# Bidirectional gated linear attention and RG-LRU block with feed-forward layer

A Trainium2 kernel in Tile, and a series of changes to it. Each change is traced through the code, then its result is given.

The kernel normalises 512 tokens, transposes them into the split pair `actH` and `actL`, and then walks one flat list of `items`, each a weight block with matmuls and optional `pre` and `post` work. For each item the main loop issues `it.pre`, `it.mm`, one `pop()` that takes at most one step from each of two queues, the split and load of later weights, and `it.post`. The weights go through three-slot rings `raw`, `whi` and `wlo`, and each product with them is three matmuls on high and low parts. PSUM is eight tags `b0` to `b7` of one slot each, and most work tags also have one slot. A new tile of such a tag takes the slot at its first write, after all accesses to the previous tile are done, so the order of issue on each engine decides whether the slot can become free.

## The inputs

The reference program's inputs, by name, type and shape:

~~~text
x_prompt: float32 [1, 256, 2048]
x_sample: float32 [1, 256, 2048]
norm_mix_pre: float32 [1, 2048]
w_in: float32 [1, 2048, 5152]
rg_conv_w: float32 [1, 4, 1024]
rg_conv_b: float32 [1, 1024]
rg_a_w_fwd: float32 [1, 4, 256, 256]
rg_a_b_fwd: float32 [1, 1024]
rg_i_w_fwd: float32 [1, 4, 256, 256]
rg_i_b_fwd: float32 [1, 1024]
rg_lambda_fwd: float32 [1, 1024]
rg_a_w_bwd: float32 [1, 4, 256, 256]
rg_a_b_bwd: float32 [1, 1024]
rg_i_w_bwd: float32 [1, 4, 256, 256]
rg_i_b_bwd: float32 [1, 1024]
rg_lambda_bwd: float32 [1, 1024]
gla_gk_w_fwd: float32 [1, 16, 512]
gla_gk_b_fwd: float32 [1, 512]
gla_gk_w_bwd: float32 [1, 16, 512]
gla_gk_b_bwd: float32 [1, 512]
gla_norm: float32 [1, 256]
w_out: float32 [1, 2048, 2048]
norm_mix_post: float32 [1, 2048]
norm_ffn_pre: float32 [1, 2048]
w_up: float32 [1, 2048, 8192]
w_down: float32 [1, 8192, 2048]
norm_ffn_post: float32 [1, 2048]
~~~

## The kernel

This version passes the check below.

~~~python
from collections import deque
from contextlib import ExitStack
import concourse.bass as bass
import concourse.tile as tile
from concourse import mybir
from concourse._compat import with_exitstack
from concourse.masks import make_identity
F32 = mybir.dt.float32
F32R = mybir.dt.float32r
I32 = mybir.dt.int32
AF = mybir.ActivationFunctionType
ALU = mybir.AluOpType
PSUM = bass.MemoryType.PSUM
DRAM = bass.MemoryType.DRAM
P = 128
D = 2048
KD = D // P
TOK = 512
SEQ = 256
NT = TOK // P
H = 4
DK = 128
DV = 256
CH = 64
RANK = 16
FF = 4 * D
NG = 8
GF = FF // P // NG
EPS = 1e-6
VC = 352
C_CONVW = 0
C_CONVB = 32
C_AF, C_IF, C_AB, C_IB = 40, 48, 56, 64
C_LAM = 72
C_GKF, C_GKB = 88, 92
C_GN = 96
NVEC = 98
class Item:
    def __init__(self, src, n, mm, pre=None, post=None):
        self.src, self.n, self.mm, self.pre, self.post = src, n, mm, pre, post
@with_exitstack
def hymba_kernel(ctx: ExitStack, tc: tile.TileContext, x, wz, wv, wg, wo, wu, wd, vec, gkw, nw, out):
    nc = tc.nc
    act, dve, pe, pool = nc.scalar, nc.vector, nc.tensor, nc.gpsimd
    const = ctx.enter_context(tc.tile_pool(name="const", bufs=1))
    ring = ctx.enter_context(tc.tile_pool(name="ring", bufs=3))
    actp = ctx.enter_context(tc.tile_pool(name="actp", bufs=1))
    mrp = ctx.enter_context(tc.tile_pool(name="mrp", bufs=1))
    psp = ctx.enter_context(tc.tile_pool(name="psp", bufs=1, space=PSUM))
    drp = ctx.enter_context(tc.tile_pool(name="drp", bufs=1, space=DRAM))
    ctx.enter_context(tc.manual_schedule())
    def bank(i):
        return psp.tile([P, 512], F32, tag=f"b{i}", name=f"b{i}")
    items = []
    raws, splits = {}, {}
    state = {"dma": 0, "split": 0}
    def issue_dma(upto):
        while state["dma"] <= upto and state["dma"] < len(items):
            i = state["dma"]
            r = ring.tile([P, 1024], F32, tag="raw", name="raw")
            nc.sync.dma_start(out=r[:, :items[i].n], in_=items[i].src)
            raws[i] = r
            state["dma"] += 1
    def issue_split(upto):
        while state["split"] <= upto and state["split"] < len(items):
            i = state["split"]
            n = items[i].n
            r = raws.pop(i)
            hi = ring.tile([P, 1024], F32R, tag="whi", name="whi")
            lo = ring.tile([P, 1024], F32R, tag="wlo", name="wlo")
            act.copy(hi[:, :n], r[:, :n])
            dve.tensor_tensor(out=lo[:, :n], in0=r[:, :n], in1=hi[:, :n].bitcast(F32), op=ALU.subtract)
            splits[i] = (hi, lo)
            state["split"] += 1
    queues = [deque(), deque()]
    def pop():
        for q in queues:
            if q:
                q.popleft()()
    vecs = const.tile([P, NVEC], F32, name="vecs")
    gkw_sb = const.tile([48, 512], F32, name="gkw_sb")
    ident = const.tile([P, P], F32, name="ident")
    ones = const.tile([P, P], F32, name="ones")
    maskf = const.tile([P, P], I32, name="maskf")
    maskb = const.tile([P, P], I32, name="maskb")
    smask = const.tile([P, 520], F32, name="smask")
    nsp = const.tile([P, 32], F32, name="nsp")
    lrT = const.tile([48, TOK], F32, name="lrT")
    stat = const.tile([P, 48], F32, name="stat")
    half = const.tile([P, 1], F32, name="half")
    mr = mrp.tile([P, KD, TOK], F32, tag="mr", name="mr")
    def mr_row(t):
        return mr[:, 4 * t:4 * t + 4, :].rearrange("p a b -> p (a b)")
    for t in range(NT):
        nc.sync.dma_start(out=mr_row(t), in_=x[t * P:(t + 1) * P, :])
    actH = actp.tile([P, KD, TOK], F32R, tag="actH", name="actH")
    actL = actp.tile([P, KD, TOK], F32R, tag="actL", name="actL")
    def table(name):
        if state.get("table") != name:
            act.preload_act_table_set(name)
            state["table"] = name
    def rstd_of(dst, src, n):
        pool.tensor_scalar(out=dst, in0=src, scalar1=1.0 / n, scalar2=EPS, op0=ALU.mult, op1=ALU.add)
        pool.tensor_tensor(out=dst, in0=dst, in1=half, op=ALU.pow)
    def split_T(h, t, j, b):
        ps = bank(b)
        for i in range(4):
            k = 4 * j + i
            pe.transpose(out=ps[:, i * P:(i + 1) * P], in_=h[:, k * P:(k + 1) * P], identity=ident)
        v = ps.rearrange("p (a b) -> p a b", b=P)
        hi = actH[:, 4 * j:4 * j + 4, t * P:(t + 1) * P]
        lo = actL[:, 4 * j:4 * j + 4, t * P:(t + 1) * P]
        act.copy(hi, v)
        dve.tensor_tensor(out=lo, in0=v, in1=hi.bitcast(F32), op=ALU.subtract)
    p1 = {}
    vs = {}
    def triple(ps, a, b, first, last):
        (ah, al), (bh, bl) = a, b
        pe.matmul(ps, lhsT=ah, rhs=bh, start=first, stop=False)
        pe.matmul(ps, lhsT=ah, rhs=bl, start=False, stop=False)
        pe.matmul(ps, lhsT=al, rhs=bh, start=False, stop=last)
    def v_mm(c, kp):
        def mm(hi, lo):
            if kp == 0:
                p1["vps"] = [bank(4 * ((c + 1) % 2) + t) for t in range(NT)]
            for t in range(NT):
                ps = p1["vps"][t]
                for kk in range(2):
                    k = 2 * kp + kk
                    sl = slice(t * P, (t + 1) * P)
                    triple(ps[:, :VC], (actH[:, k, sl], actL[:, k, sl]),
                           (hi[:, kk * VC:(kk + 1) * VC], lo[:, kk * VC:(kk + 1) * VC]),
                           kp == 0 and kk == 0, kp == 7 and kk == 1)
        return mm
    def v_post(c):
        def post():
            v = p1["v"]
            for t in range(NT):
                ps = p1["vps"][t]
                if c == 0:
                    dve.tensor_copy(p1["lr"][:, t, :], ps[:, 0:48])
                    act.copy(v[:, t, 0:16], ps[:, 16:32])
                    act.copy(v[:, t, 16:VC - 32], ps[:, 48:VC])
                else:
                    o = c * VC - 32
                    (act.copy if t % 2 else dve.tensor_copy)(v[:, t, o:o + VC], ps[:, :VC])
            if c == 0:
                queues[0].append(lambda: None)
                queues[0].append(lr_transpose)
                queues[0].append(lr_evac)
        return post
    def lr_transpose():
        p1["lrps"] = bank(4)
        for t in range(NT):
            pe.transpose(out=p1["lrps"][:48, t * P:(t + 1) * P], in_=p1["lr"][:, t, :], identity=ident)
    def lr_evac():
        act.copy(lrT, p1["lrps"][:48, :])
    for c in range(3):
        for kp in range(8):
            items.append(Item(wv[c, kp], 2 * VC, v_mm(c, kp), None, v_post(c) if kp == 7 else None))
    items[0].pre = lambda: open_p1()
    rot = {"n": 0}
    MAINB = [0, 1, 6, 7]
    def main_bank():
        b = bank(MAINB[rot["n"] % 4])
        rot["n"] += 1
        return b
    def zT_items(f, evac):
        st = {}
        def mk(hf):
            def mm(hi, lo):
                if hf == 0:
                    st["ps"] = main_bank()
                for kk in range(8):
                    k = 8 * hf + kk
                    sl = slice(kk * P, (kk + 1) * P)
                    triple(st["ps"], (hi[:, sl], lo[:, sl]), (actH[:, k, :], actL[:, k, :]), k == 0, k == 15)
            return mm
        items.append(Item(wz[f, 0], 1024, mk(0)))
        items.append(Item(wz[f, 1], 1024, mk(1), None, lambda: evac(st["ps"])))
        return items[-1]
    def wk(tag, dt=F32, shape=(P, TOK)):
        return p1["pool"].tile(list(shape), dt, tag=tag, name=tag)
    gd = {}
    def q_evac(h):
        def f(ps):
            q = wk("q")
            act.activation(q, ps, AF.Copy, scale=DK ** -0.5)
            gd["q", h] = q
        return f
    def k_evac(h):
        def f(ps):
            k = wk("k")
            dve.tensor_copy(k, ps)
            gd["k", h] = k
            steps = gla_steps(h)
            queues[0].extend(steps)
        return f
    def rev(t, lo, hi):
        return t[:, lo:hi][:, ::-1]
    def gla_steps(h):
        s = {}
        mA = mr[:, 8 + 2 * h, :]
        mB = mr[:, 9 + 2 * h, :]
        hv = slice(h * DV, (h + 1) * DV)
        v = p1["v"]
        def lg(d, b):
            ps = bank(b)
            pe.matmul(ps, lhsT=gkw_sb[32 * d:32 * d + RANK, h * DK:(h + 1) * DK],
                      rhs=lrT[32 * d:32 * d + RANK, :], start=True, stop=True)
            s["lg", d] = ps
        tmp = {}
        def dec_a():
            table("exp_and_others")
            for d in range(2):
                ps = s["lg", d]
                bias = vecs[:, (C_GKF, C_GKB)[d] + h:(C_GKF, C_GKB)[d] + h + 1]
                tmp[d] = (wk("t1"), wk("t2")) if d == 0 else (mA, mB)
                m, e = tmp[d]
                act.activation(e, ps, AF.Abs, bias=bias)
                act.activation(e, e, AF.Exp, scale=-1.0)
                dve.tensor_scalar(out=m, in0=ps, scalar1=bias, scalar2=0.0, op0=ALU.add, op1=ALU.min)
        def dec_b():
            table("natural_log")
            for d in range(2):
                m, e = tmp[d]
                act.activation(e, e, AF.Ln, bias=1.0)
                dve.tensor_tensor(out=m, in0=m, in1=e, op=ALU.subtract)
                if d == 0:
                    dve.tensor_tensor_scan(out=e, data0=smask[:, 0:TOK], data1=m, initial=0.0,
                                           op0=ALU.mult, op1=ALU.add)
                else:
                    dve.tensor_tensor_scan(out=rev(e, 0, TOK), data0=rev(smask, 1, TOK + 1), data1=rev(m, 0, TOK),
                                           initial=0.0, op0=ALU.mult, op1=ALU.add)
                c3 = e.rearrange("p (c i) -> p c i", i=CH)
                last = c3[:, :, CH - 1:CH] if d == 0 else c3[:, :, 0:1]
                dve.tensor_tensor(out=m.rearrange("p (c i) -> p c i", i=CH), in0=last.to_broadcast([P, 8, CH]),
                                  in1=c3, op=ALU.subtract)
        def dec_c():
            table("exp_and_others")
            for d in range(2):
                m, e = tmp[d]
                c3 = e.rearrange("p (c i) -> p c i", i=CH)
                last = c3[:, :, CH - 1:CH] if d == 0 else c3[:, :, 0:1]
                qe, ke, ks = wk(f"qe{d}"), wk(f"ke{d}"), wk(f"ks{d}")
                dec = p1["dec"].tile([P, 8], F32, tag=f"dec{d}", name=f"dec{d}")
                act.activation(qe, e, AF.Exp, scale=1.0 / 16)
                act.activation(ke, e, AF.Exp, scale=-1.0 / 16)
                act.activation(ks, m, AF.Exp, scale=1.0 / 16)
                act.activation(dec, last.rearrange("p a b -> p (a b)"), AF.Exp, scale=1.0 / 16)
                q, k = gd["q", h], gd["k", h]
                dve.tensor_tensor(out=qe, in0=qe, in1=q, op=ALU.mult)
                dve.tensor_tensor(out=ke, in0=ke, in1=k, op=ALU.mult)
                dve.tensor_tensor(out=ks, in0=ks, in1=k, op=ALU.mult)
                s["qe", d], s["ke", d], s["ks", d], s["dec", d] = qe, ke, ks, dec
        def attn(d, b):
            ps = bank(b)
            for t in range(NT):
                sl = slice(t * P, (t + 1) * P)
                pe.matmul(ps[:, sl], lhsT=s["ke", d][:, sl], rhs=s["qe", d][:, sl], start=True, stop=True)
            s["at", d] = ps
        def select(d):
            dst = (mA, mB)[d]
            pool.memset(dst, 0.0)
            m = (maskf, maskb)[d]
            for t in range(NT):
                sl = slice(t * P, (t + 1) * P)
                dve.copy_predicated(out=dst[:, sl], mask=m, data=s["at", d][:, sl])
            if d == 1:
                dve.tensor_tensor(out=mA, in0=mA, in1=mB, op=ALU.add)
        def ksT(d, b):
            ps = bank(b)
            for t in range(NT):
                sl = slice(t * P, (t + 1) * P)
                pe.transpose(out=ps[:, sl], in_=s["ks", d][:, sl], identity=ident)
            s["ktps", d] = ps
        def ksT_evac(d):
            kt = wk(f"ke{d}")
            act.copy(kt, s["ktps", d])
            s["kt", d] = kt
        def kv(d, c, b):
            ps = bank(b)
            r0 = (c % 2) * CH
            for sq in range(2):
                t = 2 * sq + c // 2
                pe.matmul(ps[:, sq * DV:(sq + 1) * DV], lhsT=s["kt", d][r0:r0 + CH, t * P:(t + 1) * P],
                          rhs=v[r0:r0 + CH, t, hv], start=True, stop=True)
            s["kv", d, c] = ps
        order = {0: [0, 1, 2], 1: [3, 2, 1]}
        home = {(0, 0): "ks0", (0, 1): "t1", (0, 2): "t2", (1, 0): "ks1", (1, 1): "t3", (1, 2): None}
        def state_up(d, n):
            c = order[d][n]
            nxt = c + 1 if d == 0 else c - 1
            tg = home[d, n]
            S = mB if tg is None else wk(tg)
            ps = s["kv", d, c]
            if n == 0:
                dve.tensor_copy(S, ps)
            else:
                prev = s["S", d, c]
                for sq in range(2):
                    sl = slice(sq * DV, (sq + 1) * DV)
                    dve.scalar_tensor_tensor(out=S[:, sl], in0=prev[:, sl],
                                             scalar=s["dec", d][:, 4 * sq + c:4 * sq + c + 1],
                                             in1=ps[:, sl], op0=ALU.mult, op1=ALU.add)
            s["S", d, nxt] = S
        def o_intra(m, b):
            ps = bank(b)
            s["o", m] = ps
            vv = slice(h * DV + m * P, h * DV + (m + 1) * P)
            for t in range(NT):
                sl = slice(t * P, (t + 1) * P)
                pe.matmul(ps[:, sl], lhsT=v[:, t, vv], rhs=mA[:, sl], start=(t == 0), stop=False)
        def o_inter(d, m):
            ps = s["o", m]
            cs = (1, 2, 3) if d == 0 else (0, 1, 2)
            for c in cs:
                for sq in range(2):
                    o = sq * DV + m * P
                    sl = slice(sq * SEQ + c * CH, sq * SEQ + (c + 1) * CH)
                    pe.matmul(ps[:, sl], lhsT=s["S", d, c][:, o:o + P], rhs=s["qe", d][:, sl],
                              start=False, stop=(d == 1 and c == cs[-1] and sq == 1))
        def s0():
            lg(0, 3)
            lg(1, 4)
        def s4():
            attn(0, 2)
            attn(1, 3)
            ksT(0, 4)
            ksT(1, 5)
        def s5():
            ksT_evac(0)
            ksT_evac(1)
            select(0)
            select(1)
            kv(0, 0, 4)
            kv(0, 1, 5)
            kv(0, 2, 2)
            kv(1, 3, 3)
        def s6():
            for n in range(3):
                state_up(0, n)
            state_up(1, 0)
            kv(1, 2, 4)
            kv(1, 1, 5)
            for m in range(2):
                o_intra(m, 2 + m)
                o_inter(0, m)
        def s7():
            state_up(1, 1)
            state_up(1, 2)
            for m in range(2):
                o_inter(1, m)
        def s8():
            for m in range(2):
                dst = (mA, mB)[m]
                act.copy(dst, s["o", m])
                sq = wk(f"ke{m}")
                act.activation(sq, s["o", m], AF.Square)
                s["sq", m] = sq
        def s8b():
            ps = bank(2)
            for m in range(2):
                pe.matmul(ps, lhsT=ones, rhs=s["sq", m], start=(m == 0), stop=(m == 1))
            s["ss"] = ps
        def s9():
            r = wk("rs")
            table("sqrt_and_others")
            act.activation(r, s["ss"], AF.Sqrt, scale=1.0 / DV, bias=stat[:, 47:48])
            dve.reciprocal(out=r, in_=r)
            for m in range(2):
                dst = (mA, mB)[m]
                dve.scalar_tensor_tensor(out=dst, in0=dst, scalar=vecs[:, C_GN + m:C_GN + m + 1], in1=r,
                                         op0=ALU.mult, op1=ALU.mult)
            gd["done", h] = True
        return [s0, dec_a, dec_b, dec_c, s4, s5, s6, s7, s8, s8b, s9]
    rg = {}
    def rx_evac(ft):
        n, m = divmod(ft, 2)
        def f(ps):
            xp = p1["xp"]
            act.copy(xp[:, :, 2:2 + SEQ], ps.rearrange("p (s t) -> p s t", s=2))
            xc = wk(f"xc{m}")
            x3 = xc.rearrange("p (s t) -> p s t", s=2)
            dve.tensor_scalar(out=x3, in0=xp[:, :, 0:SEQ], scalar1=vecs[:, C_CONVW + ft:C_CONVW + ft + 1],
                              scalar2=vecs[:, C_CONVB + ft:C_CONVB + ft + 1], op0=ALU.mult, op1=ALU.add)
            for j in range(1, 4):
                c = C_CONVW + 8 * j + ft
                dve.scalar_tensor_tensor(out=x3, in0=xp[:, :, j:j + SEQ], scalar=vecs[:, c:c + 1], in1=x3,
                                         op0=ALU.mult, op1=ALU.add)
            if m == 0:
                rg["xch"] = wk("xch", F32R, (P, 2, TOK))
                rg["xcl"] = wk("xcl", F32R, (P, 2, TOK))
            act.copy(rg["xch"][:, m, :], xc)
            dve.tensor_tensor(out=rg["xcl"][:, m, :], in0=xc, in1=rg["xch"][:, m, :].bitcast(F32), op=ALU.subtract)
            rg["xc", m] = xc
        return f
    def gate_item(ft):
        n, m = divmod(ft, 2)
        s = {}
        cols = (C_AF, C_IF, C_AB, C_IB)
        def mm(hi, lo):
            for g in range(4):
                ps = main_bank()
                for kt in range(2):
                    sl = slice((2 * g + kt) * P, (2 * g + kt + 1) * P)
                    triple(ps, (hi[:, sl], lo[:, sl]), (rg["xch"][:, kt, :], rg["xcl"][:, kt, :]), kt == 0, kt == 1)
                s["ps", g] = ps
        def post():
            table("sigmoid_and_others")
            for g in range(4):
                o = wk(f"g{g}")
                act.activation(o, s["ps", g], AF.Sigmoid, bias=vecs[:, cols[g] + ft:cols[g] + ft + 1])
                s["g", g] = o
            s["T", 0], s["T", 1] = mr[:, ft, :], wk("T")
            for d in range(2):
                act.activation(s["T", d], s["g", 2 * d], AF.Tanh, scale=nsp[:, 16 + 8 * d + ft:17 + 8 * d + ft])
            queues[1].extend([r1, lambda: r2(0), lambda: r2(1)])
        def r1():
            table("exp_and_others")
            for d in range(2):
                act.activation(s["g", 2 * d], s["g", 2 * d], AF.Exp, scale=nsp[:, 8 * d + ft:8 * d + ft + 1])
            table("sqrt_and_others")
            for d in range(2):
                act.activation(s["T", d], s["T", d], AF.Sqrt)
            xc = rg["xc", m]
            for d in range(2):
                dve.tensor_tensor(out=s["g", 2 * d + 1], in0=s["g", 2 * d + 1], in1=xc, op=ALU.mult)
        def r2(d):
            a, i, T = s["g", 2 * d], s["g", 2 * d + 1], s["T", d]
            dve.scalar_tensor_tensor(out=T, in0=a, scalar=1.0, in1=T, op0=ALU.add, op1=ALU.mult)
            dve.tensor_tensor(out=i, in0=i, in1=T, op=ALU.mult)
            for sq in range(2):
                lo, hi = sq * SEQ, (sq + 1) * SEQ
                w = (lambda t: t[:, lo:hi]) if d == 0 else (lambda t: rev(t, lo, hi))
                dve.tensor_tensor_scan(out=w(T), data0=w(a), data1=w(i), initial=0.0, op0=ALU.mult, op1=ALU.add)
            if d == 1:
                dve.tensor_tensor(out=mr[:, ft, :], in0=s["T", 0], in1=s["T", 1], op=ALU.add)
                rg["done", ft] = True
        items.append(Item(wg[ft], 1024, mm, None, post))
    def g_evac(j):
        def f(ps):
            assert gd.get(("done", j // 2))
            t = wk("rs")
            table("sigmoid_and_others")
            act.activation(t, ps, AF.Sigmoid)
            dve.tensor_tensor(out=t, in0=t, in1=ps, op=ALU.mult)
            dve.tensor_tensor(out=mr[:, 8 + j, :], in0=mr[:, 8 + j, :], in1=t, op=ALU.mult)
        return f
    def gate_evac(j):
        def f(ps):
            assert rg.get(("done", j))
            t, u = wk("k"), wk("q")
            table("sigmoid_and_others")
            act.activation(t, ps, AF.Square)
            dve.tensor_scalar(out=t, in0=t, scalar1=0.044715, scalar2=1.0, op0=ALU.mult, op1=ALU.add)
            dve.tensor_tensor(out=t, in0=t, in1=ps, op=ALU.mult)
            act.activation(u, t, AF.Tanh, scale=0.7978845608028654)
            dve.scalar_tensor_tensor(out=u, in0=u, scalar=1.0, in1=ps, op0=ALU.add, op1=ALU.mult)
            dve.scalar_tensor_tensor(out=mr[:, j, :], in0=mr[:, j, :], scalar=0.5, in1=u, op0=ALU.mult, op1=ALU.mult)
        return f
    for n in range(4):
        zT_items(n, q_evac(n))
        if n:
            gate_item(2 * n - 2)
        zT_items(4 + n, k_evac(n))
        if n:
            gate_item(2 * n - 1)
        zT_items(8 + 2 * n, rx_evac(2 * n))
        zT_items(9 + 2 * n, rx_evac(2 * n + 1))
    for j in range(8):
        zT_items(24 + j, g_evac(j))
        if j < 2:
            gate_item(6 + j)
    for j in range(8):
        last_g1 = zT_items(16 + j, gate_evac(j))
    def open_p1():
        st = ExitStack()
        p1["stack"] = st
        p1["pool"] = st.enter_context(tc.tile_pool(name="p1", bufs=1))
        p1["dec"] = st.enter_context(tc.tile_pool(name="decp", bufs=1))
        p1["v"] = wk("v", F32, (P, NT, H * DV))
        p1["lr"] = wk("lr", F32, (P, NT, 48))
        p1["xp"] = wk("xp", F32, (P, 2, SEQ + 3))
        pool.memset(p1["xp"][:, :, 0:2], 0.0)
        pool.memset(p1["xp"][:, :, SEQ + 2:SEQ + 3], 0.0)
    p2 = {}
    KPO = [4, 5, 6, 7, 0, 1, 2, 3]
    def mix_split(kp, s):
        sl = slice(s * 256, (s + 1) * 256)
        ks = slice(2 * kp, 2 * kp + 2)
        act.copy(actH[:, ks, sl], mr[:, ks, sl])
        dve.tensor_tensor(out=actL[:, ks, sl], in0=mr[:, ks, sl], in1=actH[:, ks, sl].bitcast(F32), op=ALU.subtract)
    def g1_end(post):
        def f():
            mix_split(KPO[0], 0)
            mix_split(KPO[1], 0)
            post()
        return f
    last_g1.post = g1_end(last_g1.post)
    def open_p2():
        while queues[0] or queues[1]:
            pop()
        p1["stack"].close()
        p2["f"] = ctx.enter_context(tc.tile_pool(name="fp", bufs=1))
        p2["pool"] = ctx.enter_context(tc.tile_pool(name="p2", bufs=2))
        p2["wpost"] = p2["f"].tile([P, D], F32, tag="wpost", name="wpost")
        nc.sync.dma_start(out=p2["wpost"], in_=nw[1:2, :].to_broadcast([P, D]))
    def g2_mm(s, c, j, kp):
        def mm(hi, lo):
            if j == 0:
                b0 = 2 * (c % 2)
                p2["ps"] = [bank(b0), bank(b0 + 1)]
            for i in range(2):
                t = 2 * s + i
                sl = slice(t * P, (t + 1) * P)
                for kk in range(2):
                    k = 2 * kp + kk
                    triple(p2["ps"][i], (actH[:, k, sl], actL[:, k, sl]),
                           (hi[:, kk * 512:(kk + 1) * 512], lo[:, kk * 512:(kk + 1) * 512]),
                           j == 0 and kk == 0, j == 7 and kk == 1)
        return mm
    def g2_pre(s, c, j):
        def pre():
            if s == 0 and c == 0:
                if j == 0:
                    open_p2()
                elif j < 7:
                    mix_split(KPO[j + 1], 0)
            if s == 0 and c == 1:
                mix_split(KPO[j], 1)
            if s == 0 and c == 2 and j == 0:
                nc.sync.dma_start(out=mr_row(0), in_=x[0:P, :])
                nc.sync.dma_start(out=mr_row(1), in_=x[P:2 * P, :])
                nc.sync.dma_start(out=mr_row(3), in_=nw[2:3, :].to_broadcast([P, D]))
        return pre
    def g2_post(s, c):
        def post():
            if c == 0:
                p2["mw"] = [p2["pool"].tile([P, D], F32, tag=f"mw{i}", name=f"mw{i}", bufs=1) for i in range(2)]
            for i in range(2):
                t = 2 * s + i
                ps = p2["ps"][i]
                sl = slice(c * 512, (c + 1) * 512)
                dve.tensor_tensor(out=p2["mw"][i][:, sl], in0=ps, in1=p2["wpost"][:, sl], op=ALU.mult)
                jk = p2["pool"].tile([P, 512], F32, tag="jk", name="jk")
                act.activation(jk, ps, AF.Square, accum_out=stat[:, 4 + 4 * t + c:5 + 4 * t + c])
            if c == 3:
                st = [tail_steps(2 * s + i, p2["mw"][i]) for i in range(2)]
                for a, b in zip(*st):
                    queues[0].extend([a, b])
        return post
    x1d = drp.tile([TOK, D], F32, name="x1d")
    def tail_steps(t, mw):
        slot = mr_row(t % 2)
        rs = stat[:, 20 + t:21 + t]
        rs2 = stat[:, 24 + t:25 + t]
        def a():
            dve.tensor_reduce(out=rs, in_=stat[:, 4 + 4 * t:8 + 4 * t], axis=mybir.AxisListType.X, op=ALU.add)
            rstd_of(rs, rs, D)
            dve.scalar_tensor_tensor(out=mw, in0=mw, scalar=rs, in1=slot, op0=ALU.mult, op1=ALU.add)
            act.activation(slot, mw, AF.Square, accum_out=rs2)
            rstd_of(rs2, rs2, D)
        def b():
            nc.scalar.dma_start(out=x1d[t * P:(t + 1) * P, :], in_=mw)
            dve.scalar_tensor_tensor(out=slot, in0=mw, scalar=rs2, in1=mr_row(3), op0=ALU.mult, op1=ALU.mult)
        def c():
            split_T(slot, t, 0, 4)
            split_T(slot, t, 1, 5)
        def d():
            split_T(slot, t, 2, 6)
            split_T(slot, t, 3, 7)
            if t < 2:
                nc.scalar.dma_start(out=slot, in_=x[(t + 2) * P:(t + 3) * P, :])
        return [a, b, c, d]
    for s in range(2):
        for c in range(4):
            for j, kp in enumerate(KPO):
                items.append(Item(wo[c, kp], 1024, g2_mm(s, c, j, kp), g2_pre(s, c, j),
                                  g2_post(s, c) if j == 7 else None))
    def up_items(g, fi, banks, sl):
        st = {}
        w = sl.stop - sl.start
        ft = g * GF + fi
        def mk(hf):
            def mm(hi, lo):
                if g == 0 and fi == 0 and hf == 0 and sl.start == 0:
                    p2["fH"] = p2["f"].tile([P, GF, TOK], F32R, tag="fH", name="fH")
                    p2["fL"] = p2["f"].tile([P, GF, TOK], F32R, tag="fL", name="fL")
                if hf == 0:
                    st["ps"] = bank(banks[fi % len(banks)])
                for kk in range(8):
                    k = 8 * hf + kk
                    ws = slice(kk * P, (kk + 1) * P)
                    triple(st["ps"][:, :w], (hi[:, ws], lo[:, ws]), (actH[:, k, sl], actL[:, k, sl]), k == 0, k == 15)
            return mm
        def post():
            ps = st["ps"][:, :w]
            r = p2["pool"].tile([P, 512], F32, tag="jk", name="jk")
            f = p2["pool"].tile([P, 512], F32, tag="ft", name="ft")
            act.activation(r[:, :w], ps, AF.Relu)
            dve.scalar_tensor_tensor(out=f[:, :w], in0=ps, scalar=0.0, in1=r[:, :w], op0=ALU.max, op1=ALU.mult)
            act.copy(p2["fH"][:, fi, sl], f[:, :w])
            dve.tensor_tensor(out=p2["fL"][:, fi, sl], in0=f[:, :w], in1=p2["fH"][:, fi, sl].bitcast(F32),
                              op=ALU.subtract)
        items.append(Item(wu[ft, 0], 1024, mk(0)))
        items.append(Item(wu[ft, 1], 1024, mk(1), None, post))
    def down_items(g):
        last = g == NG - 1
        for c in range(4):
            st = {}
            for kp in range(4):
                def mm(hi, lo, c=c, kp=kp, st=st):
                    if kp == 0:
                        b0 = 4 if c % 2 == 0 else 0
                        st["ps"] = [bank(b0 + t) for t in range(NT)]
                    for t in range(NT):
                        sl = slice(t * P, (t + 1) * P)
                        for kk in range(2):
                            k = 2 * kp + kk
                            triple(st["ps"][t], (p2["fH"][:, k, sl], p2["fL"][:, k, sl]),
                                   (hi[:, kk * 512:(kk + 1) * 512], lo[:, kk * 512:(kk + 1) * 512]),
                                   k == 0, k == GF - 1)
                def post(c=c, st=st):
                    cs = slice(c * 512, (c + 1) * 512)
                    for t in range(NT):
                        y = p2["y"][:, t, cs]
                        if g == 0:
                            if t % 2:
                                act.copy(y, st["ps"][t])
                            else:
                                dve.tensor_copy(y, st["ps"][t])
                            continue
                        dve.tensor_tensor(out=y, in0=st["ps"][t], in1=y, op=ALU.add)
                        if last:
                            jk = p2["pool"].tile([P, 512], F32, tag="jk", name="jk")
                            act.activation(jk, y, AF.Square, accum_out=stat[:, 4 + 4 * t + c:5 + 4 * t + c])
                            dve.tensor_tensor(out=y, in0=y, in1=p2["wpost2"][:, cs], op=ALU.mult)
                    if last and c == 3:
                        for t in range(NT):
                            final(t)
                def pre(c=c, kp=kp):
                    if g == 0 and c == 0 and kp == 0:
                        while queues[0]:
                            pop()
                        p2["y"] = mrp.tile([P, NT, D], F32, tag="mr", name="y")
                        p2["wpost2"] = p2["f"].tile([P, D], F32, tag="wpost", name="wpost2")
                        nc.sync.dma_start(out=p2["wpost2"], in_=nw[3:4, :].to_broadcast([P, D]))
                    if last and c == 0 and kp == 0:
                        p2["x1"] = actp.tile([P, NT, D], F32, tag="actH", name="x1")
                        for t in range(NT):
                            nc.scalar.dma_start(out=p2["x1"][:, t, :], in_=x1d[t * P:(t + 1) * P, :])
                items.append(Item(wd[g, c, kp], 1024, mm, pre, post if kp == 3 else None))
    def final(t):
        rs = stat[:, 20 + t:21 + t]
        dve.tensor_reduce(out=rs, in_=stat[:, 4 + 4 * t:8 + 4 * t], axis=mybir.AxisListType.X, op=ALU.add)
        rstd_of(rs, rs, D)
        dve.scalar_tensor_tensor(out=p2["x1"][:, t, :], in0=p2["y"][:, t, :], scalar=rs, in1=p2["x1"][:, t, :],
                                 op0=ALU.mult, op1=ALU.add)
        (nc.sync, nc.scalar)[t % 2].dma_start(out=out[t * P:(t + 1) * P, :], in_=p2["x1"][:, t, :])
    for fi in range(GF):
        up_items(0, fi, [0, 1, 2, 3], slice(0, 256))
    for fi in range(GF):
        up_items(0, fi, [4, 5, 6, 7], slice(256, 512))
    for g in range(NG):
        if g:
            for fi in range(GF):
                up_items(g, fi, [4, 5, 6, 7], slice(0, TOK))
        down_items(g)
    make_identity(nc, ident)
    pool.memset(half, -0.5)
    p0s = ExitStack()
    p0 = p0s.enter_context(tc.tile_pool(name="p0", bufs=2))
    wpre = p0.tile([P, D], F32, name="wpre", bufs=1)
    nc.scalar.dma_start(out=wpre, in_=nw[0:1, :].to_broadcast([P, D]))
    nc.scalar.dma_start(out=vecs, in_=vec)
    nc.scalar.dma_start(out=gkw_sb, in_=gkw)
    issue_dma(2)
    for t in range(NT):
        hh = p0.tile([P, D], F32, tag="h", name="h")
        act.activation(hh, mr_row(t), AF.Square, accum_out=stat[:, t:t + 1])
        rstd_of(stat[:, t:t + 1], stat[:, t:t + 1], D)
        dve.scalar_tensor_tensor(out=hh, in0=mr_row(t), scalar=stat[:, t:t + 1], in1=wpre, op0=ALU.mult, op1=ALU.mult)
        for j in range(4):
            split_T(hh, t, j, (4 * t + j) % 8)
    pool.memset(ones, 1.0)
    pool.memset(stat[:, 47:48], EPS)
    pool.memset(smask, 1.0)
    pool.memset(smask[:, 0:512].rearrange("p (c i) -> p c i", i=CH)[:, :, 0:1], 0.0)
    pool.memset(smask[:, 512:513], 0.0)
    mt = p0.tile([P, 2, P], F32, name="mt", bufs=1)
    pool.affine_select(out=mt[:, 0, :], in_=ones, pattern=[[1, P]], compare_op=ALU.is_ge, fill=0.0, base=0,
                       channel_multiplier=-1)
    pool.affine_select(out=mt[:, 1, :], in_=ones, pattern=[[-1, P]], compare_op=ALU.is_ge, fill=0.0, base=0,
                       channel_multiplier=1)
    pool.memset(mt[0:CH, 0, CH:P], 0.0)
    pool.memset(mt[CH:P, 1, 0:CH], 0.0)
    dve.tensor_copy(maskf, mt[:, 0, :])
    dve.tensor_copy(maskb, mt[:, 1, :])
    lam = vecs[:, C_LAM:C_LAM + 16]
    e = p0.tile([P, 6, 16], F32, name="sp", bufs=1)
    table("natural_log_exp_and_others")
    act.activation(e[:, 0], lam, AF.Abs)
    act.activation(e[:, 0], e[:, 0], AF.Exp, scale=-1.0)
    dve.tensor_scalar(out=e[:, 1], in0=e[:, 0], scalar1=2.0, scalar2=None, op0=ALU.add)
    dve.reciprocal(out=e[:, 1], in_=e[:, 1])
    dve.tensor_tensor(out=e[:, 1], in0=e[:, 0], in1=e[:, 1], op=ALU.mult)
    dve.tensor_tensor(out=e[:, 2], in0=e[:, 1], in1=e[:, 1], op=ALU.mult)
    dve.memset(e[:, 3], 2.0 / 17)
    for k in range(15, 0, -2):
        dve.tensor_tensor(out=e[:, 3], in0=e[:, 3], in1=e[:, 2], op=ALU.mult)
        dve.tensor_scalar(out=e[:, 3], in0=e[:, 3], scalar1=2.0 / k, scalar2=None, op0=ALU.add)
    dve.tensor_tensor(out=e[:, 3], in0=e[:, 3], in1=e[:, 1], op=ALU.mult)
    dve.tensor_scalar(out=e[:, 4], in0=lam, scalar1=-1.0, scalar2=0.0, op0=ALU.mult, op1=ALU.max)
    dve.tensor_tensor(out=e[:, 3], in0=e[:, 3], in1=e[:, 4], op=ALU.add)
    dve.tensor_scalar(out=nsp[:, 0:16], in0=e[:, 3], scalar1=-8.0, scalar2=None, op0=ALU.mult)
    dve.tensor_scalar(out=nsp[:, 16:32], in0=e[:, 3], scalar1=4.0, scalar2=None, op0=ALU.mult)
    p0s.close()
    issue_split(2)
    issue_dma(5)
    for i, it in enumerate(items):
        if it.pre:
            it.pre()
        it.mm(*splits.pop(i))
        pop()
        issue_split(i + 3)
        issue_dma(i + 6)
        if it.post:
            it.post()
_INS = ["x", "wz", "wv", "wg", "wo", "wu", "wd", "vec", "gkw", "nw"]
def _pack(inputs):
    import numpy as np
    g = {k: np.asarray(v) for k, v in inputs.items()}
    c = np.ascontiguousarray
    a = {}
    a["x"] = c(np.concatenate([g["x_prompt"].reshape(-1, D), g["x_sample"].reshape(-1, D)], 0))
    w = g["w_in"][0]
    rx, rgt, q, k, v, gg, lrf, lrb = np.split(w, [1024, 2048, 2560, 3072, 4096, 5120, 5136], axis=1)
    z = np.concatenate([q, k, rx, rgt, gg], 1)
    def stat_tiles(m):
        n = m.shape[1] // P
        return c(m.reshape(2, 8, P, n, P).transpose(3, 0, 2, 1, 4).reshape(n, 2, P, 1024))
    a["wz"] = stat_tiles(z)
    vv = np.concatenate([lrf, v[:, :16], lrb, v[:, 16:]], 1)
    a["wv"] = c(vv.reshape(8, 2, P, 3, VC).transpose(3, 0, 2, 1, 4).reshape(3, 8, P, 2 * VC))
    gates = np.stack([g[n][0] for n in ("rg_a_w_fwd", "rg_i_w_fwd", "rg_a_w_bwd", "rg_i_w_bwd")], 0)
    a["wg"] = c(gates.reshape(4, 4, 2, P, 2, P).transpose(1, 4, 3, 0, 2, 5).reshape(8, P, 1024))
    def mov_tiles(m):
        n = m.shape[0] // 256
        return c(m.reshape(n, 2, P, 4, 512).transpose(3, 0, 2, 1, 4).reshape(4, n, P, 1024))
    a["wo"] = mov_tiles(g["w_out"][0])
    a["wu"] = stat_tiles(g["w_up"][0])
    a["wd"] = c(g["w_down"][0].reshape(NG, 4, 2, P, 4, 512).transpose(0, 4, 1, 3, 2, 5).reshape(NG, 4, 4, P, 1024))
    cols = [g["rg_conv_w"][0].reshape(4, 8, P).transpose(2, 0, 1).reshape(P, 32)]
    for n in ("rg_conv_b", "rg_a_b_fwd", "rg_i_b_fwd", "rg_a_b_bwd", "rg_i_b_bwd", "rg_lambda_fwd", "rg_lambda_bwd",
              "gla_gk_b_fwd", "gla_gk_b_bwd", "gla_norm"):
        cols.append(g[n][0].reshape(-1, P).T)
    a["vec"] = c(np.concatenate(cols, 1))
    gk = np.zeros((48, 512), g["gla_gk_w_fwd"].dtype)
    gk[0:16] = g["gla_gk_w_fwd"][0]
    gk[32:48] = g["gla_gk_w_bwd"][0]
    a["gkw"] = gk
    a["nw"] = c(np.stack([g[n][0] for n in ("norm_mix_pre", "norm_mix_post", "norm_ffn_pre", "norm_ffn_post")], 0))
    return a
def kernel(**inputs):
    import concourse.bacc as _bacc
    import concourse.tile as _tile
    from concourse import mybir as _mybir
    from concourse.bass_utils import run_bass_kernel_spmd as _run
    packed = _pack(inputs)
    nc = _bacc.Bacc("TRN2", target_bir_lowering=False, num_devices=1)
    arrays, args = {}, []
    for name in _INS:
        arr = packed[name]
        arrays[f"in_{name}_dram"] = arr
        args.append(nc.dram_tensor(f"in_{name}_dram", arr.shape, _mybir.dt.from_np(arr.dtype), kind="ExternalInput").ap())
    args.append(nc.dram_tensor("out_0_dram", (TOK, D), F32, kind="ExternalOutput").ap())
    with _tile.TileContext(nc) as tc:
        hymba_kernel(tc, *args)
    r = _run(nc, [arrays], core_ids=[0])
    o = r.results[0]["out_0_dram"]
    return o[:SEQ].reshape(1, SEQ, D), o[SEQ:].reshape(1, SEQ, D)
~~~

## The check

Each version is built for the chip and then run in the instruction-level simulator with its race detector on. The run must end, and the outputs must be finite and agree with the reference within bounds. A version can fail by a data race (a PSUM bank conflict among them), a semaphore race, a deadlock, NaN or inf, wrong values, a read of memory that it has not written, or a refusal by the build. The simulator fills memory that was never written with NaN and refuses most reads of bytes that still belong to an earlier tile. Tile gives a tile its slot at its first write; tiles of one tag take their slots in the order in which the code first writes them, while other ready work may be reordered; a deadlock over slots is found when the kernel is built.

## Change 1, to the kernel above

~~~diff
--- before.py
+++ after.py
@@ -545,10 +545,8 @@
                 dve.tensor_tensor(out=p2["mw"][i][:, sl], in0=ps, in1=p2["wpost"][:, sl], op=ALU.mult)
                 jk = p2["pool"].tile([P, 512], F32, tag="jk", name="jk")
                 act.activation(jk, ps, AF.Square, accum_out=stat[:, 4 + 4 * t + c:5 + 4 * t + c])
-            if c == 3:
-                st = [tail_steps(2 * s + i, p2["mw"][i]) for i in range(2)]
-                for a, b in zip(*st):
-                    queues[0].extend([a, b])
+                if c == 3:
+                    queues[0].extend(tail_steps(t, p2["mw"][i]))
         return post
     x1d = drp.tile([TOK, D], F32, name="x1d")
     def tail_steps(t, mw):
~~~

The change appends the four `tail_steps` of each token tile to `queues[0]` as one run, instead of alternating the steps of the two tiles. Two things are to be checked: whether every step that reads `mw0` or `mw1` is issued before `g2_post` first writes the next tile of that tag, and whether `split_T` overwrites only `actH` and `actL` columns that no remaining `g2_mm` reads.

With `queues[0].extend(tail_steps(t, p2["mw"][i]))` the eight entries queued by `g2_post(0, 3)` are a, b, c, d of tile 0, then a, b, c, d of tile 1. One entry is popped per item, before `it.post`, so they go out in the items with s=1, c=0 and j=0 to 7. Only `a` and `b` touch `mw`, and the two `b` steps are entries 2 and 6, at j=1 and j=5. `g2_post(1, 0)` is the post of j=7 and first writes the next `mw0` and `mw1` there. Every access to the old tiles is issued ahead of that write, so both single slots come free without needing later work.

`split_T` writes columns `t * P:(t + 1) * P`, which are 0 to 255 for tiles 0 and 1. All 32 items with s=0 are issued by then, and `g2_mm` with s=1 reads columns 256 to 511. Tiles 2 and 3 write columns 256 to 511 after `g2_post(1, 3)`, when no `g2_mm` is left. Their eight steps go out within the first 16 `up_items`, which read `slice(0, 256)`.

Verdict: it passes the check.

Result: the version passed the check.

## Change 2, to the kernel above

~~~diff
--- before.py
+++ after.py
@@ -122,7 +122,7 @@
     def v_mm(c, kp):
         def mm(hi, lo):
             if kp == 0:
-                p1["vps"] = [bank(4 * ((c + 1) % 2) + t) for t in range(NT)]
+                p1["vps"] = [bank(4 * (c % 2) + t) for t in range(NT)]
             for t in range(NT):
                 ps = p1["vps"][t]
                 for kk in range(2):
@@ -150,7 +150,7 @@
                 queues[0].append(lr_evac)
         return post
     def lr_transpose():
-        p1["lrps"] = bank(4)
+        p1["lrps"] = bank(0)
         for t in range(NT):
             pe.transpose(out=p1["lrps"][:48, t * P:(t + 1) * P], in_=p1["lr"][:, t, :], identity=ident)
     def lr_evac():
~~~

The change swaps the two groups of PSUM banks that `v_mm` alternates between over `c`, and moves the `lr_transpose` output from bank 4 to bank 0. Two things are to be checked: whether `v_post(0)` has issued its reads of bank 0 before `lr_transpose` writes there, and whether `lr_evac` is issued before `v_mm` with `c` equal to 2 first writes bank 0.

`bank(4 * (c % 2) + t)` gives banks 0 to 3 for c=0, 4 to 7 for c=1 and 0 to 3 for c=2. `v_post(0)` is the post of item 7; it issues the copies out of banks 0 to 3 and only then appends an empty step, `lr_transpose` and `lr_evac`. One step is popped per item, so the empty step goes out in item 8 and `lr_transpose` in item 9. Its tile in bank 0 follows the `p1["lr"]` copy and both `v` copies of bank 0, and those wait only for matmuls of items 0 to 7. Meanwhile c=1 accumulates in banks 4 to 7, apart from it.

`lr_evac` is popped in item 10, and `act.copy(lrT, p1["lrps"][:48, :])` needs only the transposes of item 9. `v_mm(2, 0)` is item 16, six items later, so bank 0 has its last read issued before the new accumulation starts with `start` true. `v_post(2)` reads banks 0 to 3 in item 23, and the first `main_bank()`, bank 0 again, is taken in item 24.

Verdict: it passes the check.

Result: the version passed the check.

## Change 3, on top of change 1

~~~diff
--- before.py
+++ after.py
@@ -122,7 +122,7 @@
     def v_mm(c, kp):
         def mm(hi, lo):
             if kp == 0:
-                p1["vps"] = [bank(4 * ((c + 1) % 2) + t) for t in range(NT)]
+                p1["vps"] = [bank(4 * (c % 2) + t) for t in range(NT)]
             for t in range(NT):
                 ps = p1["vps"][t]
                 for kk in range(2):
@@ -178,7 +178,6 @@
             return mm
         items.append(Item(wz[f, 0], 1024, mk(0)))
         items.append(Item(wz[f, 1], 1024, mk(1), None, lambda: evac(st["ps"])))
-        return items[-1]
     def wk(tag, dt=F32, shape=(P, TOK)):
         return p1["pool"].tile(list(shape), dt, tag=tag, name=tag)
     gd = {}
@@ -194,8 +193,20 @@
             dve.tensor_copy(k, ps)
             gd["k", h] = k
             steps = gla_steps(h)
-            queues[0].extend(steps)
+            overlap(steps)
         return f
+    def overlap(steps):
+        pend = list(queues[0])
+        keep = max(len(pend) - 2, 0)
+        tail = pend[keep:]
+        merged = []
+        for n, step in enumerate(steps):
+            if n < len(tail):
+                merged.append(lambda a=tail[n], b=step: (a(), b()))
+            else:
+                merged.append(step)
+        queues[0].clear()
+        queues[0].extend(pend[:keep] + merged)
     def rev(t, lo, hi):
         return t[:, lo:hi][:, ::-1]
     def gla_steps(h):
@@ -329,22 +340,22 @@
             ksT(0, 4)
             ksT(1, 5)
         def s5():
+            select(0)
+            select(1)
             ksT_evac(0)
             ksT_evac(1)
-            select(0)
-            select(1)
-            kv(0, 0, 4)
-            kv(0, 1, 5)
-            kv(0, 2, 2)
-            kv(1, 3, 3)
+            kv(0, 0, 2)
+            kv(0, 1, 3)
+            kv(0, 2, 4)
+            kv(1, 3, 5)
         def s6():
             for n in range(3):
                 state_up(0, n)
             state_up(1, 0)
-            kv(1, 2, 4)
-            kv(1, 1, 5)
+            kv(1, 2, 2)
+            kv(1, 1, 3)
             for m in range(2):
-                o_intra(m, 2 + m)
+                o_intra(m, 4 + m)
                 o_inter(0, m)
         def s7():
             state_up(1, 1)
@@ -358,7 +369,6 @@
                 sq = wk(f"ke{m}")
                 act.activation(sq, s["o", m], AF.Square)
                 s["sq", m] = sq
-        def s8b():
             ps = bank(2)
             for m in range(2):
                 pe.matmul(ps, lhsT=ones, rhs=s["sq", m], start=(m == 0), stop=(m == 1))
@@ -373,7 +383,7 @@
                 dve.scalar_tensor_tensor(out=dst, in0=dst, scalar=vecs[:, C_GN + m:C_GN + m + 1], in1=r,
                                          op0=ALU.mult, op1=ALU.mult)
             gd["done", h] = True
-        return [s0, dec_a, dec_b, dec_c, s4, s5, s6, s7, s8, s8b, s9]
+        return [s0, dec_a, dec_b, dec_c, s4, s5, s6, s7, s8, s9]
     rg = {}
     def rx_evac(ft):
         n, m = divmod(ft, 2)
@@ -441,7 +451,7 @@
     def g_evac(j):
         def f(ps):
             assert gd.get(("done", j // 2))
-            t = wk("rs")
+            t = wk("q")
             table("sigmoid_and_others")
             act.activation(t, ps, AF.Sigmoid)
             dve.tensor_tensor(out=t, in0=t, in1=ps, op=ALU.mult)
@@ -473,7 +483,7 @@
         if j < 2:
             gate_item(6 + j)
     for j in range(8):
-        last_g1 = zT_items(16 + j, gate_evac(j))
+        zT_items(16 + j, gate_evac(j))
     def open_p1():
         st = ExitStack()
         p1["stack"] = st
@@ -491,13 +501,6 @@
         ks = slice(2 * kp, 2 * kp + 2)
         act.copy(actH[:, ks, sl], mr[:, ks, sl])
         dve.tensor_tensor(out=actL[:, ks, sl], in0=mr[:, ks, sl], in1=actH[:, ks, sl].bitcast(F32), op=ALU.subtract)
-    def g1_end(post):
-        def f():
-            mix_split(KPO[0], 0)
-            mix_split(KPO[1], 0)
-            post()
-        return f
-    last_g1.post = g1_end(last_g1.post)
     def open_p2():
         while queues[0] or queues[1]:
             pop()
@@ -525,10 +528,13 @@
             if s == 0 and c == 0:
                 if j == 0:
                     open_p2()
-                elif j < 7:
+                    mix_split(KPO[0], 0)
+                if j < 7:
                     mix_split(KPO[j + 1], 0)
             if s == 0 and c == 1:
                 mix_split(KPO[j], 1)
+            if c == 0 and j == 0:
+                p2["mw"] = [p2["pool"].tile([P, D], F32, tag=f"mw{i}", name=f"mw{i}", bufs=1) for i in range(2)]
             if s == 0 and c == 2 and j == 0:
                 nc.sync.dma_start(out=mr_row(0), in_=x[0:P, :])
                 nc.sync.dma_start(out=mr_row(1), in_=x[P:2 * P, :])
@@ -536,8 +542,6 @@
         return pre
     def g2_post(s, c):
         def post():
-            if c == 0:
-                p2["mw"] = [p2["pool"].tile([P, D], F32, tag=f"mw{i}", name=f"mw{i}", bufs=1) for i in range(2)]
             for i in range(2):
                 t = 2 * s + i
                 ps = p2["ps"][i]
~~~

The change swaps the `v_mm` bank groups, merges queued steps of adjacent heads through `overlap`, reassigns banks in `s5` and `s6`, and moves several tiles and splits. Two things are to be checked: whether bank 4 holds no open `v_mm` accumulation when `lr_transpose` writes it, and whether every bank reused by `s5`, `s6` and `s8` has had its last read issued first.

`v_post(0)` runs in item 7 and queues an empty step, `lr_transpose` and `lr_evac`, so `lr_transpose` is popped in item 9. With `bank(4 * (c % 2) + t)`, c=1 takes banks 4 to 7 in item 8 and accumulates there through item 15. `p1["lrps"] = bank(4)` asks for the same tag, which has one slot. That slot comes free after `v_post(1)` reads bank 4, and this read needs the matmuls of items 10 to 15. They stand behind the transpose on TensorE, whose matmuls start in program order (the Trainium skill, "TensorE: Matmul & The Clock Gate"). The transpose waits for the slot, the slot for the read, the read for matmuls behind the transpose. The rings fill: `whi` holds items 10 to 12, `raw` holds 13 to 15, and the load of item 16 gets no slot.

In `s5`, `select` reads banks 2 and 3 and `ksT_evac` reads 4 and 5 before the four `kv` calls. `s6` reads all four before reuse, and `s7` reads bank 2 before `s8` takes it. That place holds, but is never reached.

Verdict: it deadlocks.

Result: the version deadlocked.

~~~text
DeadlockException: Deadlock detected!
Tile b4_629 (needed by I-630, InstMatmult from kernel.py::155) is waiting for a slot of tag 'b4' (without tag= or offset=, a tile's tag is its name) of pool 'psp' (bufs=1); all of that tag's slots are held by b4_571.
Tile raw_669 (needed by I-670, InstDMACopy from kernel.py::61) is waiting for a slot of tag 'raw' (without tag= or offset=, a tile's tag is its name) of pool 'ring' (bufs=3); all of that tag's slots are held by raw_557, raw_603, raw_638.
If the tiles on a line above must be live at the same time, raise bufs= for their tag or give some of them another tag.
  line 780, in kernel: with _tile.TileContext(nc) as tc:
~~~

## Change 4, on top of change 1

~~~diff
--- before.py
+++ after.py
@@ -441,7 +441,7 @@
     def g_evac(j):
         def f(ps):
             assert gd.get(("done", j // 2))
-            t = wk("rs")
+            t = wk("q")
             table("sigmoid_and_others")
             act.activation(t, ps, AF.Sigmoid)
             dve.tensor_tensor(out=t, in0=t, in1=ps, op=ALU.mult)
@@ -529,6 +529,8 @@
                     mix_split(KPO[j + 1], 0)
             if s == 0 and c == 1:
                 mix_split(KPO[j], 1)
+            if c == 0 and j == 0:
+                p2["mw"] = [p2["pool"].tile([P, D], F32, tag=f"mw{i}", name=f"mw{i}", bufs=1) for i in range(2)]
             if s == 0 and c == 2 and j == 0:
                 nc.sync.dma_start(out=mr_row(0), in_=x[0:P, :])
                 nc.sync.dma_start(out=mr_row(1), in_=x[P:2 * P, :])
@@ -536,8 +538,6 @@
         return pre
     def g2_post(s, c):
         def post():
-            if c == 0:
-                p2["mw"] = [p2["pool"].tile([P, D], F32, tag=f"mw{i}", name=f"mw{i}", bufs=1) for i in range(2)]
             for i in range(2):
                 t = 2 * s + i
                 ps = p2["ps"][i]
@@ -570,7 +570,8 @@
             split_T(slot, t, 3, 7)
             if t < 2:
                 nc.scalar.dma_start(out=slot, in_=x[(t + 2) * P:(t + 3) * P, :])
-        return [a, b, c, d]
+        nop = lambda: None
+        return [a, nop, b, nop, c, nop, d]
     for s in range(2):
         for c in range(4):
             for j, kp in enumerate(KPO):
~~~

The change takes the `g_evac` temporary from tag `q`, creates the `mw` tiles in `g2_pre`, and puts empty steps between the `tail_steps`. Two things are to be checked: whether `dec_c` of the last head is issued before `g_evac(0)` first writes a `q` tile, and whether all steps using the first half's `mw0` and `mw1` are issued before `g2_post(1, 0)` writes their successors.

`gla_steps` returns 11 steps. From `k_evac(0)` to `k_evac(1)` there are 9 items, then 10 and 10, so 2, 3 and finally 4 old steps are left when head 3 queues its own. `dec_c` of head 3 is thus entry 8. `g_evac(0)` is the post of the seventh item after `k_evac(3)`, when seven steps have been popped.

There `t = wk("q")` wants the one `q` slot, held by head 3's tile until `dve.tensor_tensor(out=qe, in0=qe, in1=q, op=ALU.mult)` in `dec_c`. That multiply needs the `AF.Exp` that fills `qe`, which stands behind the `AF.Sigmoid` of `g_evac(0)` on ScalarE, a strict FIFO (the Trainium skill, "PSUM — Partial Sum Buffer"). Sigmoid waits for the slot, the slot for the multiply, the multiply for an Exp behind the Sigmoid. `gate_item(6)` then stops at bank 0, still unread.

The `mw` place is a second fault: 8 pops precede `g2_post(1, 0)`, and step `b` of tile 1 is entry 10. It lies past `open_p2`, which the stalled ScalarE never reaches.

Verdict: it deadlocks.

Result: the version deadlocked.

~~~text
DeadlockException: Deadlock detected!
Tile b0_3108 (needed by I-3109, InstMatmult from kernel.py::119) is waiting for a slot of tag 'b0' (without tag= or offset=, a tile's tag is its name) of pool 'psp' (bufs=1); all of that tag's slots are held by b0_3003.
Tile q_3082 (needed by I-3084, InstActivation from kernel.py::446) is waiting for a slot of tag 'q' (without tag= or offset=, a tile's tag is its name) of pool 'p1' (bufs=1); all of that tag's slots are held by q_2552.
Tile raw_3142 (needed by I-3143, InstDMACopy from kernel.py::61) is waiting for a slot of tag 'raw' (without tag= or offset=, a tile's tag is its name) of pool 'ring' (bufs=3); all of that tag's slots are held by raw_2993, raw_3041, raw_3080.
If the tiles on a line above must be live at the same time, raise bufs= for their tag or give some of them another tag.
[cut]
~~~

## Change 5, on top of change 1

~~~diff
--- before.py
+++ after.py
@@ -529,6 +529,8 @@
                     mix_split(KPO[j + 1], 0)
             if s == 0 and c == 1:
                 mix_split(KPO[j], 1)
+            if c == 0 and j == 0:
+                p2["mw"] = [p2["pool"].tile([P, D], F32, tag=f"mw{i}", name=f"mw{i}", bufs=1) for i in range(2)]
             if s == 0 and c == 2 and j == 0:
                 nc.sync.dma_start(out=mr_row(0), in_=x[0:P, :])
                 nc.sync.dma_start(out=mr_row(1), in_=x[P:2 * P, :])
@@ -536,8 +538,6 @@
         return pre
     def g2_post(s, c):
         def post():
-            if c == 0:
-                p2["mw"] = [p2["pool"].tile([P, D], F32, tag=f"mw{i}", name=f"mw{i}", bufs=1) for i in range(2)]
             for i in range(2):
                 t = 2 * s + i
                 ps = p2["ps"][i]
@@ -570,7 +570,8 @@
             split_T(slot, t, 3, 7)
             if t < 2:
                 nc.scalar.dma_start(out=slot, in_=x[(t + 2) * P:(t + 3) * P, :])
-        return [a, b, c, d]
+        nop = lambda: None
+        return [a, nop, b, nop, c, nop, d]
     for s in range(2):
         for c in range(4):
             for j, kp in enumerate(KPO):
~~~

The change creates the `mw` tiles in `g2_pre` rather than `g2_post`, and puts an empty step between consecutive `tail_steps`. Two things are to be checked: whether `split_T` for the second half is issued before `up_items` reads columns 256 to 511 of `actH`, and whether every step that uses the first half's `mw0` and `mw1` is issued before `g2_post(1, 0)` first writes the next tiles.

`[a, nop, b, nop, c, nop, d]` makes 7 entries per tile, 14 per half. For the second half they are queued by `g2_post(1, 3)` and popped one per item in `up_items`. The first 16 of those items read `slice(0, 256)`, and entry 14, the last `d`, goes out in the fourteenth. Columns 256 to 511 are first read in the seventeenth, so this place holds.

For the first half, the entries start at s=1, c=0, j=0. The eight pops up to j=7 are tile 0's seven entries and tile 1's `a`. Step `b` of tile 0 is entry 3, so `mw0` is finished; step `b` of tile 1 is entry 10, in c=1, j=1. `g2_post(1, 0)` is the post of j=7 and writes the next `mw1` with a `dve.tensor_tensor`. The one `mw1` slot is held until `b` reads the old tile with `dve.scalar_tensor_tensor`, which is issued later on the same engine. VectorE is strict FIFO (the Trainium skill, "TensorE: Matmul & The Clock Gate"). The write waits for the slot, the slot for a read behind the write, and the weight splits behind it keep all three `raw` slots.

Verdict: it deadlocks.

Result: the version deadlocked.

~~~text
DeadlockException: Deadlock detected!
Tile mw1_5018 (needed by I-5213, InstTensorTensor from kernel.py::545) is waiting for a slot of tag 'mw1' (without tag= or offset=, a tile's tag is its name) of pool 'p2' (bufs=1); all of that tag's slots are held by mw1_4377.
Tile raw_5234 (needed by I-5235, InstDMACopy from kernel.py::61) is waiting for a slot of tag 'raw' (without tag= or offset=, a tile's tag is its name) of pool 'ring' (bufs=3); all of that tag's slots are held by raw_5150, raw_5183, raw_5208.
If the tiles on a line above must be live at the same time, raise bufs= for their tag or give some of them another tag.
  line 777, in kernel: with _tile.TileContext(nc) as tc:
~~~
